# A change to a kernel

A Trainium2 kernel in Tile. Each change is traced through the code before it is run; then its result is given, and at the end why.

## The inputs

From the reference program:

~~~python
D_MODEL = 1024
BATCH = 1
SEQ = 512
DEPTH = 1
N_MIXERS = 3
EPS = 1e-6
ATTN_GROUPS = ((128, 1), (512, 4), (2048, 16))
ATTN_N_GROUPS = len(ATTN_GROUPS)
ATTN_HEADS_PER_GROUP = 8
ATTN_HEAD_DIM = 64
ATTN_BLOCK = 128
ATTN_GROUP_WIDTH = ATTN_HEADS_PER_GROUP * ATTN_HEAD_DIM
ATTN_IN_WIDTH = ATTN_N_GROUPS * 3 * ATTN_GROUP_WIDTH
CONV_CHANNELS = D_MODEL
CONV_WIDTH = 31
HGRN_EXPAND = 128
HGRN_HEADS = D_MODEL // HGRN_EXPAND
HGRN_KEY_DIM = HGRN_HEADS * HGRN_EXPAND
HGRN_HEAD_V = D_MODEL // HGRN_HEADS
HGRN_VALUE_DIM = HGRN_HEADS * HGRN_HEAD_V
HGRN_CHUNK = 64
FFN_HIDDEN = 2816
FFN_CONV_WIDTH = 3
N_ATTN_LAYERS = len(range(0, DEPTH, N_MIXERS))
N_CONV_LAYERS = len(range(1, DEPTH, N_MIXERS))
N_HGRN_LAYERS = len(range(2, DEPTH, N_MIXERS))
MEM_LEN = 256
BLOCK = 128
WINDOW = 128
DA_HEADS = 8
DA_HEAD_DIM = 64
DA_V_DIM = 2 * DA_HEAD_DIM
WA_HEADS = 16
WA_KV_HEADS = 4
WA_HEAD_DIM = 64
XA_HEADS = 4
XA_HEAD_DIM = 256
N_BRANCH = 3
IN_W = sum(IN_WIDTHS)
def setup_inputs(seed=0):
    out = dict(first_inputs(seed))
    for name, value in second_inputs(seed + 1).items():
        if name != "x":
            out[name + "_2"] = value
    return out
def setup_inputs(seed=0):
    import zlib
    import numpy as np
    out = dict(_drawn_inputs(seed))
    spreads = {}
    factors = {'mixer_norm': 5.975,
     'ffn_norm': 2.765,
     'attn_q_gain': 8.0,
     'attn_k_gain': 8.0,
     'mem_norm_g_2': 8.0,
     'da_lambda_q1_2': 2.908,
     'da_subln_g_2': 21.504,
     'wa_sink_2': 64.0,
     'ffn_conv_b': 5.329,
     'da_lambda_k2_2': 5.722,
     'w_wa_o_2': 5.561,
     'ffn_norm_g_2': 8.0,
     'w_router_2': 2.784,
     'w_exp_gate_2': 2.791}
    for name, (base, spread) in spreads.items():
        noise = np.random.default_rng([zlib.crc32(name.encode()), seed]).standard_normal(out[name].shape)
        drawn = base * np.exp(spread * noise) if base else spread * noise
        out[name] = __import__('jax').numpy.asarray(drawn.astype(out[name].dtype))
    for name, factor in factors.items():
        out[name] = (out[name] * factor).astype(out[name].dtype)
    return out
~~~

## The kernel

This version passes the check below. Parts that the changes do not touch are left out, as marked.

~~~python
import math
from contextlib import ExitStack
import numpy as np
import concourse.bacc as _bacc
import concourse.bass as bass
import concourse.tile as tile
from concourse import mybir
from concourse.bass_utils import run_bass_kernel_spmd
F32 = mybir.dt.float32
F32R = mybir.dt.float32r
BF16 = mybir.dt.bfloat16
AF = mybir.ActivationFunctionType
ALU = mybir.AluOpType
AX = mybir.AxisListType
P = 128
S = 512
D = 1024
NT = S // P
KT = D // P
EPS = 1e-6
NEG = -1.0e30
BIG = 3.0e38
FH = 2816
HALF = (slice(0, 64), slice(64, 128))
NF = FH // P
CFG = dict(w2=3, a1=(2, 2, 2, 2, 3, 3), da=(2, 2, 2, 2, 3, 3), wa=(2, 2, 3, 1, 4, 4), xa=(2, 2, 2, 2, 2, 2), gd=(0, 1, 2, 3, 4), gw=(0, 2, 4, 6, 8, 10, 12))
NE = 16
CAP = 64
LAM_INIT = 0.8 - 0.6 * float(np.exp(-0.3 * 0))
def tokens(t):
    return slice(t * P, (t + 1) * P)
class Ctx:
    def __init__(self, nc, tc, ins):
        self.nc, self.tc, self.ins = nc, tc, ins
        self.n = 0
    def uid(self, s):
        self.n += 1
        return f"{s}_{self.n}"
    def pool(self, stack, name, bufs=1, psum=False, dram=False, side=None):
        kw = {}
        if psum:
            kw["space"] = bass.MemoryType.PSUM
        if dram:
            kw["space"] = bass.MemoryType.DRAM
        else:
            kw["reuse_waits"] = "tile"
        if side is not None:
            kw["side"] = side
        return stack.enter_context(self.tc.tile_pool(name=name, bufs=bufs, **kw))
    def t(self, pool, shape, dtype=F32, tag=None, bufs=None):
        kw = {}
        if bufs is not None:
            kw["bufs"] = bufs
        return pool.tile(list(shape), dtype, tag=tag, name=self.uid(tag or "t"), **kw)
    def split(self, hi, lo, src):
        self.nc.scalar.copy(hi, src)
        self.nc.vector.tensor_sub(lo, src, hi.bitcast(F32))
    def weights(self, src, n):
        nc = self.nc
        pool, tag, bufs = self.wf[self.nw % len(self.wf)]
        self.nw += 1
        wf = self.t(pool, [P, self.wn], F32, tag, bufs)[:, 0:n]
        nc.sync.dma_start(wf, src)
        wh = self.t(self.wpool, [P, self.wn], F32R, "wh", self.nwh)[:, 0:n]
        wl = self.t(self.wpool, [P, self.wn], F32R, "wl", self.nwh)[:, 0:n]
        self.split(wh, wl, wf)
        return wh, wl
    def weight_pool(self, pool, wn, nwf, nwh):
        self.wpool, self.wn, self.nwh, self.nw = pool, wn, nwh, 0
        self.wf = [(pool, "wf", nwf)] * nwf
    def stack_k(self, kh, kl, src, scale, view=(lambda z: z, lambda z: z)):
        nc, order = self.nc, view[1]
        for j in range(2):
            own, other = HALF[j], HALF[1 - j]
            sc = scale if isinstance(scale, float) else scale[own]
            v = view[0](src[own])
            nc.scalar.activation(order(kh[own, j]), v, AF.Copy, scale=sc)
            nc.vector.scalar_tensor_tensor(order(kl[own]), v, sc, order(kh[own, j]).bitcast(F32),
                                           ALU.mult, ALU.subtract)
            nc.scalar.copy(kh[other, j], kh[own, j].bitcast(F32))
    def stack_q(self, qs, src, scale, own, view=(lambda z: z, lambda z: z)):
        nc, order = self.nc, view[1]
        for j in range(2):
            sc = scale if isinstance(scale, float) else scale[HALF[j]]
            v = view[0](src[HALF[j]])
            up, low = HALF[own[j]], HALF[1 - own[j]]
            nc.scalar.activation(order(qs[up, j]), v, AF.Copy, scale=sc)
            nc.vector.scalar_tensor_tensor(order(qs[low, j]), v, sc, order(qs[up, j]).bitcast(F32),
                                           ALU.mult, ALU.subtract)
    def scores(self, out, q, kh, kl, own):
        self.nc.tensor.matmul(out, q, kh, start=True, stop=False)
        self.nc.tensor.matmul(out, q[HALF[own]], kl[HALF[own]], start=False, stop=True)
    def move(self, dst, src):
        self.nc.sync.dma_start(dst.bitcast(F32), src.bitcast(F32))
    def mm3(self, out, ah, al, bh, bl, first, last):
        nc = self.nc
        nc.tensor.matmul(out, ah, bh, start=first, stop=False)
        nc.tensor.matmul(out, ah, bl, start=False, stop=False)
        nc.tensor.matmul(out, al, bh, start=False, stop=last)
    def rstd(self, pool, out, ssum, n, width):
        nc = self.nc
        ms = self.t(pool, [P, width], F32, f"ms{width}", 4)
        nc.vector.tensor_scalar(ms, ssum, 1.0 / n, EPS, ALU.mult, ALU.add)
        nc.gpsimd.tensor_tensor(out, ms, self.mhalf[:, 0:width], ALU.pow)
    def norm(self, pool, x, nt, gain):
        nc = self.nc
        for tt in range(nt):
            xn = self.t(pool, [P, D], F32, "xn", 2)
            ss = self.t(pool, [P, 1], F32, "nss", 4)
            nc.scalar.activation(xn, x[:, tt, :], AF.Square, accum_out=ss)
            rs = self.t(pool, [P, 1], F32, "nrs", 4)
            self.rstd(pool, rs, ss, D, 1)
            nc.vector.scalar_tensor_tensor(xn, x[:, tt, :], rs, gain, ALU.mult, ALU.mult)
            yield tt, xn
    def transposed(self, ps, tt, xn, hi, lo, perm=False, tag="t"):
        nc = self.nc
        for k4 in range(0, KT, 4):
            pt = self.t(ps, [P, 512], F32, tag)
            for k in range(4):
                nc.tensor.transpose(
                    pt[:, k * P:(k + 1) * P], xn[:, (k4 + k) * P:(k4 + k + 1) * P], self.ident
                )
            if perm:
                src = pt.rearrange("p (k i r) -> p k r i", k=4, r=4)
                view = lambda z: z[:, k4:k4 + 4, :].rearrange(
                    "p k (r i) -> p k r i", r=4)[:, :, :, 32 * tt:32 * tt + 32]
                for k in range(4):
                    s, h, l = src[:, k], view(hi)[:, k], view(lo)[:, k]
                    self.split(h, l, s)
            else:
                src = pt.rearrange("p (k t) -> p k t", k=4)
                sl = (slice(None), slice(k4, k4 + 4), slice(tt * P, (tt + 1) * P))
                self.split(hi[sl], lo[sl], src)
    def load_x(self, x):
        for tt in range(NT):
            self.nc.sync.dma_start(x[:, tt, :], self.ins["x"][tt * P:(tt + 1) * P, :])
    def gain_row(self, pool, name, tag="gain"):
        g = self.t(pool, [P, D], F32, tag, 1)
        self.nc.sync.dma_start(g, self.ins[name].partition_broadcast(P))
        return g
def attention1(c, oTh, oTl):
    nc, tc, ins = c.nc, c.tc, c.ins
    with ExitStack() as st:
        c.weight_pool(c.pool(st, "a1w", side="right"), 1536, 3, 3)
        sb = c.pool(st, "a1")
        dr = c.pool(st, "a1d", dram=True)
        pg = c.pool(st, "a1pg", CFG["a1"][0], psum=True)
        pss = c.pool(st, "a1ps", CFG["a1"][1], psum=True)
        pst = c.pool(st, "a1pt", CFG["a1"][2], psum=True)
        pso = c.pool(st, "a1po", CFG["a1"][3], psum=True)
        m0 = c.t(sb, [P, 256], F32, "m0")
        nc.sync.dma_start(m0, ins["mask0"])
        m12 = c.t(sb, [P, 256], F32, "m12")
        nc.sync.dma_start(m12, ins["mask12"])
        qg = c.t(sb, [P, 6], F32, "qg")
        nc.sync.dma_start(qg, ins["qkgain"])
        for g in range(3):
            nc.vector.tensor_scalar(qg[:, 2 * g:2 * g + 1], qg[:, 2 * g:2 * g + 1], 0.125, None, ALU.mult)
        hi = c.t(sb, [P, KT, S], F32R, "hTh")
        lo = c.t(sb, [P, KT, S], F32R, "hTl")
        with ExitStack() as s2:
            np_ = c.pool(s2, "a1n")
            gain = c.gain_row(np_, "mixer_norm")
            x = c.t(np_, [P, NT, D], F32, "x0")
            c.load_x(x)
            for tt, xn in c.norm(np_, x, NT, gain):
                c.transposed(pst, tt, xn, hi, lo, perm=True)
        sb = c.pool(st, "a1b")
        def project(p, g):
            ws = [c.weights(ins["w_in_1"][((p * 3 + g) * 2 + h)], 1536) for h in range(2)]
            qk = c.t(sb, [P, 4, 256], F32, "qk", 2)
            vv = c.t(sb, [P, 4, 2, P], F32R, "vv", 3)
            for r in range(4):
                ps = c.t(pg, [P, 512], F32, "g")[:, 0:384]
                for k in range(KT):
                    wh, wl = ws[k // 4]
                    o = (k % 4) * 384
                    tok = slice(r * P, (r + 1) * P)
                    c.mm3(ps, hi[:, k, tok], lo[:, k, tok], wh[:, o:o + 384], wl[:, o:o + 384],
                          k == 0, k == KT - 1)
                sq = c.t(sb, [P, 256], F32, "sq", 2)
                nc.scalar.activation(sq, ps[:, 0:256], AF.Square)
                ss = c.t(sb, [P, 4], F32, "qss", 2)
                nc.vector.tensor_reduce(ss, sq.rearrange("p (h d) -> p h d", h=4), AX.X, ALU.add)
                rs = c.t(sb, [P, 4], F32, "qrs", 2)
                c.rstd(sb, rs, ss, 64, 4)
                nc.vector.tensor_tensor(
                    qk[:, r].rearrange("p (h d) -> p h d", h=4),
                    ps[:, 0:256].rearrange("p (h d) -> p h d", h=4),
                    rs.unsqueeze(2).broadcast_to([P, 4, 64]), ALU.mult)
                pv = ps[:, 256:384].rearrange("p (h d) -> p h d", h=2)
                c.split(vv[:, r, :, 0:64], vv[:, r, :, 64:128], pv)
# ... lines 193 to 301 left out
    nc, ins, x = c.nc, c.ins, c.x
    with ExitStack() as st:
        pg = c.pool(st, "p1g", 4, psum=True)
        for cc in range(2):
# ... lines 306 to 314 left out
def ffn1(c):
    nc, ins, x = c.nc, c.ins, c.x
    NH = NF // 2
    with ExitStack() as st:
        sb = c.pool(st, "f1")
# ... lines 320 to 337 left out
        sb = c.pool(st, "f1b")
        hh = c.t(sb, [P, NH, S], F32R, "hh")
        hl = c.t(sb, [P, NH, S], F32R, "hl")
        for half in range(2):
# ... lines 342 to 376 left out
        return mh, ml
def split_scaled(c, hi, lo, src, scale):
    c.nc.scalar.activation(hi, src, AF.Copy, scale=scale)
    c.nc.vector.scalar_tensor_tensor(lo, src, scale, hi.bitcast(F32), ALU.mult, ALU.subtract)
def keep(c, b, kt, hi, lo):
    c.move(c.oT[b][0][kt], hi)
    c.move(c.oT[b][1][kt], lo)
def gates(c, sb, pg, hi, lo, chunk):
    nc = c.nc
    b, cq = divmod(chunk, 4)
    wh, wl = c.weights(c.ins["gates"][b, cq], 2048)
    for s in range(2):
        ps = c.t(pg, [P, 512], F32, "g")
        for k in range(KT):
            w = slice(k * 256 + s * P, k * 256 + (s + 1) * P)
            c.mm3(ps, wh[:, w], wl[:, w], hi[:, k, :], lo[:, k, :], k == 0, k == KT - 1)
        tg = c.t(sb, [P, S], F32, "tg", 2)
        nc.scalar.activation(tg, ps, AF.Tanh, scale=0.5)
        nc.sync.dma_start(c.gate[b, cq * 2 + s], tg)
def diff_attention(c, hi, lo):
    nc, ins = c.nc, c.ins
    with ExitStack() as st:
        sb = c.pool(st, "da")
# ... lines 400 to 491 left out
    nc, ins = c.nc, c.ins
    with ExitStack() as st:
        sb = c.pool(st, "wa")
# ... lines 495 to 502 left out
        def project(name, n):
            wh, wl = c.weights(ins[name][n], 2048)
            for s in range(2):
                ps = c.t(pg, [P, 512], F32, "g")
                for k in range(KT):
                    w = slice(k * 256 + s * P, k * 256 + (s + 1) * P)
                    c.mm3(ps, wh[:, w], wl[:, w], hi[:, k, :], lo[:, k, :], k == 0, k == KT - 1)
                yield s, ps
        kh = c.t(sb, [P, 4, S], F32R, "kh")
        kl = c.t(sb, [P, 2, S], F32R, "kl")
        for s, ps in project("wa_kv", 0):
            c.stack_k(kh[:, 2 * s:2 * s + 2], kl[:, s], ps, 1.0)
        vw = c.t(sb, [P, NT, 4, P], F32R, "vw")
        wh, wl = c.weights(ins["wa_kv"][1], 2048)
        for tt in range(NT):
# ... lines 518 to 576 left out
def memory_attention(c, hi, lo, mh, ml):
    nc, ins = c.nc, c.ins
    with ExitStack() as st:
        sb = c.pool(st, "xa")
# ... lines 581 to 610 left out
        sb = c.pool(st, "xab")
        for h in range(4):
# ... lines 613 to 623 left out
            for i2 in range(0, NT, 2):
# ... lines 625 to 637 left out
                for k in range(4):
                    nc.tensor.transpose(pt[:, tokens(k)], p[:, tokens(k)], c.ident)
                ah = c.t(sb, [P, 512], F32R, "ah", CFG["xa"][5])
                al = c.t(sb, [P, 512], F32R, "al", CFG["xa"][5])
                c.split(ah, al, pt)
                nc.vector.reciprocal(sm[:, 0, i2:i2 + 2], sm[:, 1, i2:i2 + 2])
                for i in (i2, i2 + 1):
                    po = c.t(pso, [P, 512], F32, "o")[:, 0:256]
                    v = slice(h * 256, (h + 1) * 256)
                    for k in range(2):
                        n = (i - i2) * 2 + k
                        c.mm3(po, ah[:, tokens(n)], al[:, tokens(n)], mv[0][:, k, v], mv[1][:, k, v],
                              k == 0, k == 1)
                    nc.scalar.activation(o[:, i], po, AF.Copy, scale=sm[:, 0, i:i + 1])
            for s in range(2):
                pt = c.t(pst, [P, 512], F32, "t")
                for i in range(NT):
                    nc.tensor.transpose(pt[:, tokens(i)], o[:, i, tokens(s)], c.ident)
                oh = c.t(sb, [P, S], F32R, "oh", 1)
                ol = c.t(sb, [P, S], F32R, "ol", 1)
                c.split(oh, ol, pt)
                keep(c, 2, 2 * h + s, oh, ol)
def merge(c):
    nc, ins, x = c.nc, c.ins, c.x
    with ExitStack() as st:
        sb = c.pool(st, "mg")
        pg = c.pool(st, "mgg", 6, psum=True)
        mg = c.t(sb, [P, KT, S], F32, "mg")
        with ExitStack() as s2:
            sb2 = c.pool(s2, "mg2")
            for b in range(3):
# ... lines 669 to 672 left out
                for cq in range(4):
                    wh, wl = c.weights(ins["w_branch"][b, cq], 2048)
                    for s in range(2):
                        d = cq * 2 + s
                        tg = c.t(sb2, [P, S], F32, "tg", 4)
                        nc.sync.dma_start(tg, c.gate[b, d])
                        po = c.t(pg, [P, 512], F32, "g")
                        for k in range(KT):
                            w = slice(k * 256 + s * P, k * 256 + (s + 1) * P)
                            c.mm3(po, wh[:, w], wl[:, w], oh[:, k, :], ol[:, k, :], k == 0, k == KT - 1)
                        dst = mg[:, d] if b == 0 else tg
                        nc.vector.scalar_tensor_tensor(dst, tg, 1.0, po, ALU.add, ALU.mult)
                        if b:
                            nc.gpsimd.tensor_tensor(mg[:, d], mg[:, d], tg, ALU.add)
        sb = c.pool(st, "mg3")
        mh = c.t(sb, [P, KT, S], F32R, "mh")
        ml = c.t(sb, [P, KT, S], F32R, "ml")
        for d in range(KT):
            split_scaled(c, mh[:, d], ml[:, d], mg[:, d], 0.5)
        for cc in range(2):
            ws = [c.weights(ins["w_out_2"][cc, n], 2048) for n in range(2)]
            for tt in range(NT):
                ps = c.t(pg, [P, 512], F32, "g")
                for k in range(KT):
                    wh, wl = ws[k // 4]
                    w = slice((k % 4) * 512, (k % 4 + 1) * 512)
                    c.mm3(ps, mh[:, k, tokens(tt)], ml[:, k, tokens(tt)], wh[:, w], wl[:, w],
                          k == 0, k == KT - 1)
                xs = x[:, tt, cc * 512:(cc + 1) * 512]
                nc.vector.tensor_add(xs, ps, xs)
def mix2(c, mem, dr):
    with ExitStack() as st:
        c.gate = c.t(dr, [3, KT, P, S], F32, "gate")
        c.oT = [[c.t(dr, [KT, P, S], F32R, f"oT{b}{n}") for n in range(2)] for b in range(3)]
        sb = c.pool(st, "m2")
        hi = c.t(sb, [P, KT, S], F32R, "xTh")
        lo = c.t(sb, [P, KT, S], F32R, "xTl")
        memory_attention(c, hi, lo, *mem)
        diff_attention(c, hi, lo)
        window_attention(c, hi, lo)
    merge(c)
def experts(c, out):
    nc, ins, x = c.nc, c.ins, c.x
    with ExitStack() as st:
        w2 = c.pool(st, "w2", side="right")
        c.wf, c.nw = [(c.wpool, "wf", 3)] * 3 + [(w2, "wf", CFG["w2"])] * CFG["w2"], 0
        sb = c.pool(st, "ex")
        h2 = [c.t(sb, [P, NT, D], F32R, n) for n in ("h2h", "h2l")]
        E = c.t(sb, [P, NT, NE * CAP], F32R, "E")
        posT = c.t(sb, [NE, S], BF16, "posT")
        pick = c.t(sb, [NE, NE], BF16, "pick")
        aff2 = c.t(sb, [P, NT, NE, 2], F32R, "aff2")
        fold = c.t(sb, [P, CAP], F32, "fold")
        nc.sync.dma_start(fold, ins["fold"])
        slot = c.t(sb, [P, 1], F32, "slot")
        nc.sync.dma_start(slot, ins["slot"])
        with ExitStack() as s2:
            rb = c.pool(s2, "rt")
            pst = c.pool(s2, "rtt", 2, psum=True)
            psm = c.pool(s2, "rtm", 1, psum=True)
            tri = c.t(rb, [P, P], BF16, "tri")
            ones = c.t(rb, [P, P], BF16, "ones")
            iota = c.t(rb, [P, CAP], F32, "iota")
            tf = c.t(rb, [P, P], F32, "tf")
            wr = c.t(rb, [P, KT, NE], F32, "wr")
            for d, n in ((tf, "tri"), (iota, "iota"), (wr, "router")):
                nc.sync.dma_start(d, ins[n])
            nc.gpsimd.tensor_copy(tri, tf)
            nc.gpsimd.tensor_copy(pick, c.ident[0:NE, 0:NE])
            nc.vector.memset(ones, 1.0)
            r2 = c.t(rb, [P, KT, 2 * NE], F32R, "r2")
            c.split(r2[:, :, 0:NE], r2[:, :, NE:2 * NE], wr)
            gain = c.gain_row(rb, "ffn_norm_2")
            pl = c.t(psm, [P, NT, 2 * NE], F32, "pl")
            for tt, xn in c.norm(rb, x, NT, gain):
                hT = [c.t(rb, [P, KT, P], F32R, n, 1) for n in ("hTh", "hTl")]
                c.transposed(pst, 0, xn, hT[0], hT[1])
                c.split(h2[0][:, tt], h2[1][:, tt], xn)
                for k in range(KT):
                    nc.tensor.matmul(pl[:, tt], hT[0][:, k], r2[:, k], start=k == 0, stop=False)
                    nc.tensor.matmul(pl[:, tt], hT[1][:, k], r2[:, k], start=False, stop=k == KT - 1)
            lg = c.t(rb, [P, NT, NE], F32, "lg")
            aff = c.t(rb, [P, NT, NE], F32, "aff")
            st4 = c.t(rb, [P, 2, NT], F32, "st4")
            nc.scalar.copy(lg, pl[:, :, NE:2 * NE])
            nc.vector.tensor_add(lg, pl[:, :, 0:NE], lg)
            nc.vector.tensor_reduce(st4[:, 0], lg, AX.X, ALU.max)
            b4 = lambda z: z.unsqueeze(2).broadcast_to([P, NT, NE])
            nc.vector.tensor_tensor(lg, lg, b4(st4[:, 0]), ALU.subtract)
            nc.scalar.activation(aff, lg, AF.Exp)
            nc.vector.tensor_reduce(st4[:, 1], aff, AX.X, ALU.add)
            nc.vector.reciprocal(st4[:, 1], st4[:, 1])
            nc.vector.tensor_tensor(aff, aff, b4(st4[:, 1]), ALU.mult)
            c.split(aff2[:, :, :, 0], aff2[:, :, :, 1], aff)
            work = c.t(rb, [NE, S], F32, "work")
            pt = c.t(pst, [P, 512], F32, "t")
            for tt in range(NT):
                nc.tensor.transpose(pt[0:NE, tokens(tt)], aff[:, tt], c.ident)
            nc.vector.tensor_copy(work, pt[0:NE])
            m8 = c.t(rb, [NE, 8], F32, "m8")
            for _ in range(CAP // 8):
                nc.vector.max(m8, work)
                nc.vector.match_replace(work, m8, work, -1.0)
            nc.vector.tensor_scalar(work, work, 0.0, None, ALU.is_lt)
            sel = c.t(rb, [P, NT, NE], BF16, "sel")
            pt = c.t(pst, [P, 512], F32, "t")
            for tt in range(NT):
                nc.tensor.transpose(pt[:, tt * NE:(tt + 1) * NE], work[:, tokens(tt)], c.ident[0:NE, 0:NE])
            nc.vector.tensor_copy(sel.rearrange("p a e -> p (a e)"), pt[:, 0:NT * NE])
            pp = c.t(psm, [P, NT, NE], F32, "pp")
            for tt in range(NT):
                for b in range(tt + 1):
                    nc.tensor.matmul(pp[:, tt], tri if b == tt else ones, sel[:, b], start=b == 0, stop=b == tt)
            pos = c.t(rb, [P, NT, NE], F32, "pos")
            nc.vector.scalar_tensor_tensor(pos, pp, 1.0, sel, ALU.add, ALU.mult)
            nc.vector.tensor_scalar(pos, pos, 1.0, None, ALU.subtract)
            for tt in range(NT):
                nc.vector.tensor_tensor(
                    E[:, tt].rearrange("p (e c) -> p e c", e=NE),
                    iota.unsqueeze(1).broadcast_to([P, NE, CAP]),
                    pos[:, tt].unsqueeze(2).broadcast_to([P, NE, CAP]), ALU.is_equal)
            pt = c.t(pst, [P, 512], F32, "t")
            for tt in range(NT):
                nc.tensor.transpose(pt[0:NE, tokens(tt)], pos[:, tt], c.ident)
            nc.vector.tensor_copy(posT, pt[0:NE])
        wk = c.pool(st, "exk")
        pau = c.pool(st, "exau", 2, psum=True)
        py = c.pool(st, "exy", 1, psum=True)
        pm = c.pool(st, "exm", 2, psum=True)
        g2 = c.t(wk, [P, NE], F32, "g2")
        pgm = c.t(pm, [P, 512], F32, "m")[0:CAP, 0:2 * NE]
        for e in range(NE):
            for tt in range(NT):
                nc.tensor.matmul(pgm[:, 2 * e:2 * e + 2], E[:, tt, e * CAP:(e + 1) * CAP], aff2[:, tt, e],
                                 start=tt == 0, stop=tt == NT - 1)
        pgv = pgm.rearrange("p (e n) -> p e n", n=2)
        nc.scalar.copy(g2[0:CAP], pgv[:, :, 1])
        nc.vector.tensor_add(g2[0:CAP], pgv[:, :, 0], g2[0:CAP])
        nc.vector.tensor_copy(g2[CAP:P], g2[0:CAP])
        G = 2
        xes = c.r16()
        def gather(e):
            xe = xes[:, e // G % 2].rearrange("p (k e n c) -> p k e n c", k=KT, e=G, n=2)
            for k in range(KT):
                pt = c.t(pm, [P, 512], F32, "m")
                for n in range(2):
                    for tt in range(NT):
                        nc.tensor.matmul(pt[:, n * G * CAP:(n + 1) * G * CAP], h2[n][:, tt, tokens(k)],
                                         E[:, tt, e * CAP:(e + G) * CAP], start=tt == 0, stop=tt == NT - 1)
                nc.scalar.copy(xe[:, k].rearrange("p e n c -> p n e c"),
                               pt[:, 0:2 * G * CAP].rearrange("p (n e c) -> p n e c", n=2, e=G))
            return xe
        ahead = gather(0)
        for e in range(NE):
            if e % G == 0:
                xe = ahead
            xs = lambda k: xe[:, k, e % G].rearrange("p n c -> p (n c)")
            hT = c.t(wk, [P, 16, 2, CAP], F32R, "hT", 1)
            for fc in range(4):
                au = []
                for n, name in enumerate(("exp_gate", "exp_up")):
                    ps = c.t(pau, [P, 512], F32, f"au{n}")
                    for half in range(2):
                        wh, wl = c.weights(ins[name][e, fc, half], 2048)
                        for k in range(4):
                            w = slice(k * 512, (k + 1) * 512)
                            kk = half * 4 + k
                            nc.tensor.matmul(ps, xs(kk), wh[:, w], start=kk == 0, stop=False)
                            nc.tensor.matmul(ps, xs(kk), wl[:, w], start=False, stop=kk == KT - 1)
                    raw = c.t(wk, [P, 512], F32, "raw", 2)
                    nc.scalar.copy(raw, ps)
                    pt = c.t(pm, [P, 512], F32, "m")[:, 0:256]
                    for k in range(4):
                        nc.tensor.matmul(pt[:, k * CAP:(k + 1) * CAP], raw[:, tokens(k)], fold, start=True, stop=True)
                    au.append(pt)
                hs = c.t(wk, [P, 256], F32, "hs", 2)
                nc.scalar.activation(hs, au[0], AF.Silu)
                nc.vector.tensor_mul(hs, au[1], hs)
                f4 = slice(fc * 4, fc * 4 + 4)
                c.split(hT[:, f4, 0], hT[:, f4, 1], hs.rearrange("p (k c) -> p k c", k=4))
            y = c.t(py, [P, D], F32, "y")
            for ch in range(8):
                if ch == 2 and e % G == G - 1 and e + 1 < NE:
                    ahead = gather(e + 1)
                wh, wl = c.weights(ins["exp_down"][e, ch], 2048)
                for k in range(2):
                    f = ch * 2 + k
                    hf = hT[:, f].rearrange("p n c -> p (n c)")
                    for cc in range(2):
                        w = slice(k * D + cc * 512, k * D + cc * 512 + 512)
                        o = y[:, cc * 512:(cc + 1) * 512]
                        nc.tensor.matmul(o, hf, wh[:, w], start=f == 0, stop=False)
                        nc.tensor.matmul(o, hf, wl[:, w], start=False, stop=f == 15)
            yh = c.t(wk, [P, D], F32R, "yh", 1)
            yl = c.t(wk, [P, D], F32R, "yl", 1)
            split_scaled(c, yh, yl, y, g2[:, e:e + 1])
            pt = c.t(pm, [P, 512], F32, "m")
            nc.tensor.matmul(pt, pick[:, e:e + 1].broadcast_to([NE, P]), posT, start=True, stop=True)
            ET = c.t(wk, [P, S], F32R, "ET", 1)
            nc.vector.tensor_scalar(ET, pt, slot, None, ALU.is_equal)
            for tt in range(NT):
                for cc in range(2):
                    pt = c.t(pm, [P, 512], F32, "m")
                    w = slice(cc * 512, (cc + 1) * 512)
                    nc.tensor.matmul(pt, ET[:, tokens(tt)], yh[:, w], start=True, stop=False)
                    nc.tensor.matmul(pt, ET[:, tokens(tt)], yl[:, w], start=False, stop=True)
                    nc.vector.tensor_add(x[:, tt, w], pt, x[:, tt, w])
    with ExitStack() as st:
        sb = c.pool(st, "fin")
        gain = c.gain_row(sb, "final_norm")
        for tt, xn in c.norm(sb, x, NT, gain):
            nc.sync.dma_start(out[tokens(tt), :], xn)
def body(nc, tc, ins, out, stop=None):
    c = Ctx(nc, tc, ins)
    with ExitStack() as st:
        cp = c.pool(st, "const")
        c.ident = c.t(cp, [P, P], F32, "ident")
        nc.sync.dma_start(c.ident, ins["ident"])
        c.mhalf = c.t(cp, [P, 16], F32, "mhalf")
        nc.vector.memset(c.mhalf, -0.5)
        rp = c.pool(st, "r16", side="right")
        c.r16 = lambda: c.t(rp, [P, 2, 2048], F32R, "r16", 1)
        oT = c.r16()
        oTh, oTl = (oT[:, n].rearrange("p (k s) -> p k s", k=4) for n in range(2))
        attention1(c, oTh, oTl)
        c.weight_pool(c.pool(st, "w", side="right"), 2048, 3, 3)
        c.x = c.t(c.pool(st, "x"), [P, NT, D], F32, "x")
        c.load_x(c.x)
        project1(c, oTh, oTl)
        mem = None
        if stop != "attn1":
            mem = ffn1(c)
        if stop not in ("attn1", "ffn1"):
            mix2(c, mem, c.pool(st, "oTd", dram=True))
        if stop is None:
            experts(c, out)
        else:
            for tt in range(NT):
                nc.sync.dma_start(out[tt * P:(tt + 1) * P, :], c.x[:, tt, :])
def layouts(a):
    f = lambda z: np.ascontiguousarray(np.asarray(z, np.float32))
    o = {}
    o["x"] = f(a["x"]).reshape(S, D)
    i = np.arange(P)
    o["ident"] = np.eye(P, dtype=np.float32)
    q, k = i[:, None], np.arange(256)[None, :]
    o["mask0"] = np.where((k >= q) & (k - P <= q), 0.0, NEG).astype(np.float32)
    k1 = i[None, :]
    o["mask12"] = np.concatenate(
        [np.where(k1 <= q, 0.0, NEG), np.where((k1 <= q) & ((q - k1) % 4 == 0), 0.0, NEG)], 1
    ).astype(np.float32)
    o["qkgain"] = f(np.stack([np.tile(np.asarray(a[n])[0, g], 2) for g in range(3)
                              for n in ("attn_q_gain", "attn_k_gain")], 1))
    o["mixer_norm"] = f(a["mixer_norm"]).reshape(D)
    w = f(a["attn_w_in"]).reshape(2, 4, P, 3, 3, 4, P)
    o["w_in_1"] = f(w.transpose(5, 3, 0, 2, 1, 4, 6)).reshape(24, P, 1536)
    o["w_out_1"] = f(f(a["attn_w_out"]).reshape(4, P, 2, 512).transpose(2, 1, 0, 3)).reshape(2, P, 2048)
    o["ffn_norm"] = f(a["ffn_norm"]).reshape(D)
    w = np.concatenate([f(a["ffn_conv_w"])[0], f(a["ffn_conv_b"])], 0)
    o["conv"] = f(w.reshape(4, 2, NF, P).transpose(3, 2, 1, 0))
    w = f(a["ffn_w_up"]).reshape(KT, P, 2, NF, P)
    o["ffn_up"] = f(w.transpose(3, 1, 0, 2, 4)).reshape(NF, P, 2048)
    w = f(a["ffn_w_down"]).reshape(NF, P, 2, 512)
    o["ffn_down"] = f(w.transpose(2, 1, 0, 3))
    o["mem"] = f(a["mem_2"]).reshape(256, D)
    for n in ("attn_norm", "mem_norm", "ffn_norm"):
        o[n + "_2" if n != "mem_norm" else n] = f(a[n + "_g_2"]).reshape(D)
    o["lambdas"] = f(np.stack([np.asarray(a[f"da_lambda_{n}_2"])[0] for n in ("q1", "k1", "q2", "k2")]))
    o["subln"] = f(a["da_subln_g_2"]).reshape(P, 1)
    o["sink"] = f(a["wa_sink_2"]).reshape(16)
    dist = np.abs(i[:, None] - (np.arange(896)[None] - 384)).astype(np.float32)
    sl = np.exp2(-8.0 * np.arange(1, 9, dtype=np.float32) / 8).astype(np.float32)
    o["alibi"] = -(sl[:, None, None] * dist)
    dist = np.abs(i[:, None] - (np.arange(384)[None] - P)).astype(np.float32)
    sl = np.exp2(-8.0 * np.arange(1, 17, dtype=np.float32) / 16).astype(np.float32)
    o["band"] = np.where(dist <= P, -(sl[:, None, None] * dist), np.float32(NEG)).astype(np.float32)
    w = f(a["w_in_2"])[0]
    offs = np.cumsum([0, 1024, 1024, 1024, 1024, 256, 256, 1024, 3072])
    cut = [w[:, offs[n]:offs[n + 1]] for n in range(8)]
    def stationary(z):
        return f(z.reshape(KT, P, -1, 256).transpose(2, 1, 0, 3)).reshape(-1, P, 2048)
    def moving(z):
        return f(z.reshape(2, 4, P, -1, 512).transpose(3, 0, 2, 1, 4)).reshape(-1, 2, P, 2048)
    qk = np.stack([cut[0].reshape(D, 8, P), cut[1].reshape(D, 8, P)], 2)
    o["da_qk"] = stationary(qk.reshape(D, 2048))
    o["da_v"] = moving(cut[2])
    o["wa_q"] = stationary(cut[3])
    o["wa_kv"] = np.concatenate([stationary(cut[4]), stationary(cut[5])])
    o["xa_q"] = stationary(cut[6])
    o["gates"] = stationary(cut[7]).reshape(3, 4, P, 2048)
    o["w_branch"] = np.stack([stationary(f(a[n])[0]) for n in ("w_da_o_2", "w_wa_o_2", "w_xa_o_2")])
    o["w_out_2"] = moving(f(a["w_out_2"])[0])
    w = f(a["w_mem_kv_2"])[0]
    o["mem_k"] = stationary(w[:, :D])
    o["mem_v"] = moving(w[:, D:])
    o["router"] = f(f(a["w_router_2"]).reshape(KT, P, NE).transpose(1, 0, 2))
    o["final_norm"] = f(a["final_norm_g_2"])
    o["tri"] = np.triu(np.ones((P, P), np.float32), 1)
    o["iota"] = np.tile(np.arange(CAP, dtype=np.float32), (P, 1))
    o["slot"] = (np.arange(P) % CAP).astype(np.float32).reshape(P, 1)
    o["fold"] = np.tile(np.eye(CAP, dtype=np.float32), (2, 1))
    for n in ("gate", "up"):
        w = f(a[f"w_exp_{n}_2"]).reshape(NE, 2, 4, P, 4, 512)
        o["exp_" + n] = f(w.transpose(0, 4, 1, 3, 2, 5)).reshape(NE, 4, 2, P, 2048)
    w = f(a["w_exp_down_2"]).reshape(NE, 8, 2, P, D)
    o["exp_down"] = f(w.transpose(0, 1, 3, 2, 4)).reshape(NE, 8, P, 2048)
    return o
def kernel(**inputs):
    arrays = layouts(inputs)
    nc = _bacc.Bacc("TRN2", target_bir_lowering=False, num_devices=1)
    ins = {
        n: nc.dram_tensor(n, v.shape, mybir.dt.from_np(v.dtype), kind="ExternalInput").ap()
        for n, v in arrays.items()
    }
    out = nc.dram_tensor("out_0_dram", (S, D), F32, kind="ExternalOutput").ap()
    with tile.TileContext(nc, schedule_with_timeline_sim=True) as tc:
        body(nc, tc, ins, out)
    nc.finalize()
    r = run_bass_kernel_spmd(nc, [arrays], core_ids=[0])
    return r.results[0]["out_0_dram"].reshape(1, S, D)
~~~

## The check

Each version is built for the chip and then run in the instruction-level simulator with its race detector on. The run must end, and the outputs must be finite and agree with the reference within bounds. A version can fail by a data race, a semaphore race, a deadlock, NaN or inf, wrong values, a read of memory that it has not written, or a refusal by the build. The simulator fills memory that was never written with NaN and refuses most reads of bytes that still belong to an earlier tile. Tile gives a tile its slot at its first write; tiles of one tag take their slots in the order in which the code first writes them, while other ready work may be reordered; a deadlock over slots is found when the kernel is built.

## Change 1, to the kernel above

~~~diff
--- before.py
+++ after.py
@@ -23,7 +23,7 @@
 FH = 2816
 HALF = (slice(0, 64), slice(64, 128))
 NF = FH // P
-CFG = dict(w2=3, a1=(2, 2, 2, 2, 3, 3), da=(2, 2, 2, 2, 3, 3), wa=(2, 2, 3, 1, 4, 4), xa=(2, 2, 2, 2, 2, 2), gd=(0, 1, 2, 3, 4), gw=(0, 2, 4, 6, 8, 10, 12))
+CFG = dict(w2=6, native=(), padd=(0, 1, 2, 3), a1=(2, 2, 2, 2, 3, 3), da=(2, 2, 2, 2, 3, 3), wa=(2, 2, 3, 1, 4, 4), xa=(2, 2, 2, 2, 2, 2), gd=(0, 1, 2, 3, 4), gw=(0, 2, 4, 6, 8, 10, 12))
 NE = 16
 CAP = 64
 LAM_INIT = 0.8 - 0.6 * float(np.exp(-0.3 * 0))
@@ -65,6 +65,12 @@
         wl = self.t(self.wpool, [P, self.wn], F32R, "wl", self.nwh)[:, 0:n]
         self.split(wh, wl, wf)
         return wh, wl
+    def native(self, src, n):
+        pool, tag, bufs = self.wf[self.nw % len(self.wf)]
+        self.nw += 1
+        wf = self.t(pool, [P, self.wn], F32, tag, bufs)[:, 0:n]
+        self.nc.sync.dma_start(wf, src)
+        return wf
     def weight_pool(self, pool, wn, nwf, nwh):
         self.wpool, self.wn, self.nwh, self.nw = pool, wn, nwh, 0
         self.wf = [(pool, "wf", nwf)] * nwf
@@ -102,10 +108,10 @@
         ms = self.t(pool, [P, width], F32, f"ms{width}", 4)
         nc.vector.tensor_scalar(ms, ssum, 1.0 / n, EPS, ALU.mult, ALU.add)
         nc.gpsimd.tensor_tensor(out, ms, self.mhalf[:, 0:width], ALU.pow)
-    def norm(self, pool, x, nt, gain):
+    def norm(self, pool, x, nt, gain, out=None):
         nc = self.nc
         for tt in range(nt):
-            xn = self.t(pool, [P, D], F32, "xn", 2)
+            xn = self.t(pool, [P, D], F32, "xn", 2) if out is None else out[:, tt]
             ss = self.t(pool, [P, 1], F32, "nss", 4)
             nc.scalar.activation(xn, x[:, tt, :], AF.Square, accum_out=ss)
             rs = self.t(pool, [P, 1], F32, "nrs", 4)
@@ -717,11 +723,12 @@
         w2 = c.pool(st, "w2", side="right")
         c.wf, c.nw = [(c.wpool, "wf", 3)] * 3 + [(w2, "wf", CFG["w2"])] * CFG["w2"], 0
         sb = c.pool(st, "ex")
-        h2 = [c.t(sb, [P, NT, D], F32R, n) for n in ("h2h", "h2l")]
-        E = c.t(sb, [P, NT, NE * CAP], F32R, "E")
+        h2 = c.t(sb, [P, NT, D], F32, "h2")
+        pos = c.t(sb, [P, NT, NE], F32, "pos")
+        aff = c.t(sb, [P, NT, NE], F32, "aff")
+        iota = c.t(sb, [P, CAP], F32, "iota")
         posT = c.t(sb, [NE, S], BF16, "posT")
         pick = c.t(sb, [NE, NE], BF16, "pick")
-        aff2 = c.t(sb, [P, NT, NE, 2], F32R, "aff2")
         fold = c.t(sb, [P, CAP], F32, "fold")
         nc.sync.dma_start(fold, ins["fold"])
         slot = c.t(sb, [P, 1], F32, "slot")
@@ -732,7 +739,6 @@
             psm = c.pool(s2, "rtm", 1, psum=True)
             tri = c.t(rb, [P, P], BF16, "tri")
             ones = c.t(rb, [P, P], BF16, "ones")
-            iota = c.t(rb, [P, CAP], F32, "iota")
             tf = c.t(rb, [P, P], F32, "tf")
             wr = c.t(rb, [P, KT, NE], F32, "wr")
             for d, n in ((tf, "tri"), (iota, "iota"), (wr, "router")):
@@ -744,15 +750,13 @@
             c.split(r2[:, :, 0:NE], r2[:, :, NE:2 * NE], wr)
             gain = c.gain_row(rb, "ffn_norm_2")
             pl = c.t(psm, [P, NT, 2 * NE], F32, "pl")
-            for tt, xn in c.norm(rb, x, NT, gain):
-                hT = [c.t(rb, [P, KT, P], F32R, n, 1) for n in ("hTh", "hTl")]
+            for tt, xn in c.norm(rb, x, NT, gain, h2):
+                hT = [c.t(rb, [P, KT, P], F32R, n, 2) for n in ("hTh", "hTl")]
                 c.transposed(pst, 0, xn, hT[0], hT[1])
-                c.split(h2[0][:, tt], h2[1][:, tt], xn)
                 for k in range(KT):
                     nc.tensor.matmul(pl[:, tt], hT[0][:, k], r2[:, k], start=k == 0, stop=False)
                     nc.tensor.matmul(pl[:, tt], hT[1][:, k], r2[:, k], start=False, stop=k == KT - 1)
             lg = c.t(rb, [P, NT, NE], F32, "lg")
-            aff = c.t(rb, [P, NT, NE], F32, "aff")
             st4 = c.t(rb, [P, 2, NT], F32, "st4")
             nc.scalar.copy(lg, pl[:, :, NE:2 * NE])
             nc.vector.tensor_add(lg, pl[:, :, 0:NE], lg)
@@ -763,7 +767,6 @@
             nc.vector.tensor_reduce(st4[:, 1], aff, AX.X, ALU.add)
             nc.vector.reciprocal(st4[:, 1], st4[:, 1])
             nc.vector.tensor_tensor(aff, aff, b4(st4[:, 1]), ALU.mult)
-            c.split(aff2[:, :, :, 0], aff2[:, :, :, 1], aff)
             work = c.t(rb, [NE, S], F32, "work")
             pt = c.t(pst, [P, 512], F32, "t")
             for tt in range(NT):
@@ -783,49 +786,51 @@
             for tt in range(NT):
                 for b in range(tt + 1):
                     nc.tensor.matmul(pp[:, tt], tri if b == tt else ones, sel[:, b], start=b == 0, stop=b == tt)
-            pos = c.t(rb, [P, NT, NE], F32, "pos")
             nc.vector.scalar_tensor_tensor(pos, pp, 1.0, sel, ALU.add, ALU.mult)
             nc.vector.tensor_scalar(pos, pos, 1.0, None, ALU.subtract)
-            for tt in range(NT):
-                nc.vector.tensor_tensor(
-                    E[:, tt].rearrange("p (e c) -> p e c", e=NE),
-                    iota.unsqueeze(1).broadcast_to([P, NE, CAP]),
-                    pos[:, tt].unsqueeze(2).broadcast_to([P, NE, CAP]), ALU.is_equal)
             pt = c.t(pst, [P, 512], F32, "t")
             for tt in range(NT):
                 nc.tensor.transpose(pt[0:NE, tokens(tt)], pos[:, tt], c.ident)
             nc.vector.tensor_copy(posT, pt[0:NE])
         wk = c.pool(st, "exk")
         pau = c.pool(st, "exau", 2, psum=True)
-        py = c.pool(st, "exy", 1, psum=True)
+        py = c.pool(st, "exy", 2, psum=True)
         pm = c.pool(st, "exm", 2, psum=True)
-        g2 = c.t(wk, [P, NE], F32, "g2")
-        pgm = c.t(pm, [P, 512], F32, "m")[0:CAP, 0:2 * NE]
-        for e in range(NE):
-            for tt in range(NT):
-                nc.tensor.matmul(pgm[:, 2 * e:2 * e + 2], E[:, tt, e * CAP:(e + 1) * CAP], aff2[:, tt, e],
-                                 start=tt == 0, stop=tt == NT - 1)
-        pgv = pgm.rearrange("p (e n) -> p e n", n=2)
-        nc.scalar.copy(g2[0:CAP], pgv[:, :, 1])
-        nc.vector.tensor_add(g2[0:CAP], pgv[:, :, 0], g2[0:CAP])
-        nc.vector.tensor_copy(g2[CAP:P], g2[0:CAP])
         G = 2
         xes = c.r16()
         def gather(e):
+            E = c.t(wk, [P, NT, G, CAP], F32, "E", 1)
+            nc.vector.tensor_tensor(
+                E, iota.unsqueeze(1).unsqueeze(1).broadcast_to([P, NT, G, CAP]),
+                pos[:, :, e:e + G].unsqueeze(3).broadcast_to([P, NT, G, CAP]), ALU.is_equal)
+            Es = E.rearrange("p t e c -> p t (e c)")
             xe = xes[:, e // G % 2].rearrange("p (k e n c) -> p k e n c", k=KT, e=G, n=2)
-            for k in range(KT):
+            xn = c.t(wk, [P, D], F32, "xnat", 1)
+            for cc in range(2):
                 pt = c.t(pm, [P, 512], F32, "m")
-                for n in range(2):
-                    for tt in range(NT):
-                        nc.tensor.matmul(pt[:, n * G * CAP:(n + 1) * G * CAP], h2[n][:, tt, tokens(k)],
-                                         E[:, tt, e * CAP:(e + G) * CAP], start=tt == 0, stop=tt == NT - 1)
-                nc.scalar.copy(xe[:, k].rearrange("p e n c -> p n e c"),
-                               pt[:, 0:2 * G * CAP].rearrange("p (n e c) -> p n e c", n=2, e=G))
-            return xe
+                w = slice(cc * 512, (cc + 1) * 512)
+                for tt in range(NT):
+                    nc.tensor.matmul(pt, Es[:, tt], h2[:, tt, w], start=tt == 0, stop=tt == NT - 1)
+                nc.scalar.copy(xn[:, w], pt)
+            for k4 in range(0, KT, 4):
+                pt = c.t(pm, [P, 512], F32, "m")
+                for k in range(4):
+                    nc.tensor.transpose(pt[:, tokens(k)], xn[:, tokens(k4 + k)], c.ident)
+                ks = slice(k4, k4 + 4)
+                pv = pt.rearrange("p (k e c) -> p k e c", k=4, e=G)
+                c.split(xe[:, ks, :, 0], xe[:, ks, :, 1], pv)
+            pt = c.t(pm, [P, 512], F32, "m")
+            for tt in range(NT):
+                nc.tensor.matmul(pt[:, 0:G], Es[:, tt], aff[:, tt, e:e + G], start=tt == 0, stop=tt == NT - 1)
+            g2 = c.t(wk, [P, G], F32, "g2", 2)
+            for j in range(G):
+                for half in HALF:
+                    nc.vector.tensor_copy(g2[half, j:j + 1], pt[HALF[j], j:j + 1])
+            return xe, g2
         ahead = gather(0)
         for e in range(NE):
             if e % G == 0:
-                xe = ahead
+                xe, g2 = ahead
             xs = lambda k: xe[:, k, e % G].rearrange("p n c -> p (n c)")
             hT = c.t(wk, [P, 16, 2, CAP], F32R, "hT", 1)
             for fc in range(4):
@@ -833,6 +838,13 @@
                 for n, name in enumerate(("exp_gate", "exp_up")):
                     ps = c.t(pau, [P, 512], F32, f"au{n}")
                     for half in range(2):
+                        if (fc, n, half) in CFG["native"]:
+                            wf = c.native(ins[name][e, fc, half], 2048)
+                            for k in range(4):
+                                kk = half * 4 + k
+                                nc.tensor.matmul(ps, xs(kk).bitcast(F32), wf[:, k * 512:(k + 1) * 512],
+                                                 start=kk == 0, stop=kk == KT - 1)
+                            continue
                         wh, wl = c.weights(ins[name][e, fc, half], 2048)
                         for k in range(4):
                             w = slice(k * 512, (k + 1) * 512)
@@ -850,33 +862,31 @@
                 nc.vector.tensor_mul(hs, au[1], hs)
                 f4 = slice(fc * 4, fc * 4 + 4)
                 c.split(hT[:, f4, 0], hT[:, f4, 1], hs.rearrange("p (k c) -> p k c", k=4))
-            y = c.t(py, [P, D], F32, "y")
-            for ch in range(8):
-                if ch == 2 and e % G == G - 1 and e + 1 < NE:
-                    ahead = gather(e + 1)
-                wh, wl = c.weights(ins["exp_down"][e, ch], 2048)
-                for k in range(2):
-                    f = ch * 2 + k
-                    hf = hT[:, f].rearrange("p n c -> p (n c)")
-                    for cc in range(2):
-                        w = slice(k * D + cc * 512, k * D + cc * 512 + 512)
-                        o = y[:, cc * 512:(cc + 1) * 512]
-                        nc.tensor.matmul(o, hf, wh[:, w], start=f == 0, stop=False)
-                        nc.tensor.matmul(o, hf, wl[:, w], start=False, stop=f == 15)
-            yh = c.t(wk, [P, D], F32R, "yh", 1)
-            yl = c.t(wk, [P, D], F32R, "yl", 1)
-            split_scaled(c, yh, yl, y, g2[:, e:e + 1])
             pt = c.t(pm, [P, 512], F32, "m")
             nc.tensor.matmul(pt, pick[:, e:e + 1].broadcast_to([NE, P]), posT, start=True, stop=True)
             ET = c.t(wk, [P, S], F32R, "ET", 1)
             nc.vector.tensor_scalar(ET, pt, slot, None, ALU.is_equal)
-            for tt in range(NT):
-                for cc in range(2):
+            for cc in range(2):
+                y = c.t(py, [P, 512], F32, "y")
+                for f4 in range(4):
+                    if cc == 0 and f4 == 2 and e % G == G - 1 and e + 1 < NE:
+                        ahead = gather(e + 1)
+                    wh, wl = c.weights(ins["exp_down"][e, cc, f4], 2048)
+                    for k in range(4):
+                        f = f4 * 4 + k
+                        hf = hT[:, f].rearrange("p n c -> p (n c)")
+                        w = slice(k * 512, (k + 1) * 512)
+                        nc.tensor.matmul(y, hf, wh[:, w], start=f == 0, stop=False)
+                        nc.tensor.matmul(y, hf, wl[:, w], start=False, stop=f == 15)
+                yh = c.t(wk, [P, 512], F32R, "yh", 2)
+                yl = c.t(wk, [P, 512], F32R, "yl", 2)
+                split_scaled(c, yh, yl, y, g2[:, e % G:e % G + 1])
+                for tt in range(NT):
                     pt = c.t(pm, [P, 512], F32, "m")
-                    w = slice(cc * 512, (cc + 1) * 512)
-                    nc.tensor.matmul(pt, ET[:, tokens(tt)], yh[:, w], start=True, stop=False)
-                    nc.tensor.matmul(pt, ET[:, tokens(tt)], yl[:, w], start=False, stop=True)
-                    nc.vector.tensor_add(x[:, tt, w], pt, x[:, tt, w])
+                    xs_ = x[:, tt, cc * 512:(cc + 1) * 512]
+                    nc.tensor.matmul(pt, ET[:, tokens(tt)], yh, start=True, stop=False)
+                    nc.tensor.matmul(pt, ET[:, tokens(tt)], yl, start=False, stop=True)
+                    (nc.gpsimd if tt in CFG["padd"] else nc.vector).tensor_tensor(xs_, pt, xs_, ALU.add)
     with ExitStack() as st:
         sb = c.pool(st, "fin")
         gain = c.gain_row(sb, "final_norm")
@@ -974,8 +984,8 @@
     for n in ("gate", "up"):
         w = f(a[f"w_exp_{n}_2"]).reshape(NE, 2, 4, P, 4, 512)
         o["exp_" + n] = f(w.transpose(0, 4, 1, 3, 2, 5)).reshape(NE, 4, 2, P, 2048)
-    w = f(a["w_exp_down_2"]).reshape(NE, 8, 2, P, D)
-    o["exp_down"] = f(w.transpose(0, 1, 3, 2, 4)).reshape(NE, 8, P, 2048)
+    w = f(a["w_exp_down_2"]).reshape(NE, 4, 4, P, 2, 512)
+    o["exp_down"] = f(w.transpose(0, 4, 1, 3, 2, 5)).reshape(NE, 2, 4, P, 2048)
     return o
 def kernel(**inputs):
     arrays = layouts(inputs)
~~~

### Trace

**Step 1. The hunks.**
- `CFG`: `w2` 3 to 6 (slots of tag `wf` in pool `w2`); new `native=()`, `padd=(0, 1, 2, 3)`.
- `native`: new loader without a split, on tag `wf`.
- `norm`: optional `out`; `xn` becomes `out[:, tt]`.
- Pool `ex`: `h2` one F32 tile; `pos`, `aff`, `iota` move in; `E`, `aff2` leave.
- Pool `rt`: `iota`, `aff`, `pos` allocations removed; norm writes `h2`; `hTh`/`hTl` get 2 slots; the splits into `h2` and `aff2` and the `E` loop go.
- `exy` goes to 2 slots; the `pgm`/`g2` block goes.
- `gather`: builds `E`, `xnat`, `xe` and `g2` for each pair, through five tiles of tag `m`.
- Gate/up loop: `native` branch.
- Down loop: `ET` moves ahead, `cc` becomes the outer loop, `y` is [P, 512], `yh`/`yl` have 2 slots, and the add into `x` picks its engine by `padd`.
- `layouts`: `exp_down` becomes (NE, 2, 4, P, 2048).

**Step 2. `native`.** `(fc, n, half) in ()` is false on every trip, so neither the branch nor the loader is traced.

**Step 3. `norm` into `h2`.** Is `h2[:, tt]` written before it is read? `activation(xn, x[:, tt, :], AF.Square, ...)` writes it, then `scalar_tensor_tensor(xn, ...)` overwrites it with the normed rows, for tt = 0..3. `c.transposed` reads it afterwards, and `gather(0)` comes after the whole loop. `pos`, `aff` and `iota` are written by `tensor_scalar(pos, ...)`, `activation(aff, ...)` and the DMA `(iota, "iota")`. All three now live in `sb`, which is still open when `s2` closes. Calls of `norm` without `out` keep tag `xn`.

**Step 4. SBUF space, per partition.** One `wf` slot is 2048 × 4 = 8 KiB, so `w2` grows from 24 to 48 KiB. `ex` loses two `h2` halves (32 KiB) and `E` (16 KiB) and gains `h2` (16 KiB), a net 32 KiB less.
- Held throughout: `const` about 0.6, `r16` 16, `w` 9 × 8 = 72, `x` 16, `w2` 48, `ex` about 18.1. Sum about 170.7 KiB.
- Router phase: `hT` 4 × 4 = 16, `gain` 4, `work` 2, `r2` 1, small tiles about 2.5; the two `xn` slots are gone. Total about 196 KiB.
- Expert phase: `E` 2, `xnat` 4, `hT` 8, `raw` 4, `hs` 2, `ET` 2, `yh`/`yl` 8. Total about 201 KiB.

About 208 KiB is usable, so roughly 7 KiB remain. Whether `project1` or `ffn1` leave a pool open is in lines left out; against the passing version both phases shrink (router: +24 −32 +8 −8; experts: +24 −32 +6).

**Step 5. PSUM banks.** `pau`: tags `au0`, `au1` × 2 = 4 banks. `py`: 2 × one bank of 512 fp32 = 2, where it was one tile of two banks. `pm`: 2. The total is 8 of 8.

**Step 6. Values in `gather`.** For e = 0, `E[p, t, j, c]` is 1 where `pos[p, t, j] == c`. `Es[:, tt]` is [128 tokens, 128 columns], column j·64 + c. `matmul(pt, Es[:, tt], h2[:, tt, w])` puts slot (j, c) on partition j·64 + c, accumulated over tt = 0..3 with `start=tt == 0`, both operands F32. Both halves of `xn` are copied out before the transposes. For k4 = 0 and 4, `pt[:, tokens(k)]` holds feature rows against (e c) columns, 4 × 2 × 64 = 512, matching `pv`; the split writes n = 0 and n = 1 of `xe` for all eight k. `xs(k)` reads (n c) as before. The last call is `gather(14)`, from e = 13, slice 14:16, inside NE.

**Step 7. `g2`.** `pt[:, 0:2]` holds, at row j·64 + c and column j', the affinity for expert e + j' of the token in that slot. `pt[HALF[j], j]` is the diagonal block, copied to both halves of `g2[:, j]`. All four [64, 1] pieces are written, from the two columns that the matmul wrote. Each copy has one input, in PSUM, so the hang of two SBUF inputs in different quadrants cannot arise here.

**Step 8. Slots.** Can a tag wait on a reader that comes later?
- `g2` has 2 slots. `gather(2)` is traced at e = 1, cc = 0, f4 = 2, while the first `g2` is still to be read by `split_scaled` at e = 1; it takes the second slot. `gather(4)` at e = 3 reuses the first, last read at e = 1.
- `E` and `xnat` have 1 slot and are read only within their own `gather`.
- Tag `m`: the `ET` tile is released by `tensor_scalar(ET, pt, ...)` before the down loop; each tile in `gather` has its readers traced directly after its matmuls.
- `xes` half `e // 2 % 2`: `gather(2)` writes half 1 while e = 1 has read half 0.
- The open group on `y` sits in a `py` bank, so a `start=True` on an `m` bank clears none of its bits.

No cycle forms.

**Step 9. `exp_down`.** Axes (e, f4, k, p, cc, col) transposed by (0, 4, 1, 3, 2, 5) give (e, cc, f4, p, k, col). `ins["exp_down"][e, cc, f4]` at columns k·512 holds hidden rows (f4·4 + k)·128 + p, which is `f = f4 * 4 + k`. The group starts at f = 0 and stops at f = 15 for each cc. The indices agree.

**Step 10. The add into `x`.** The line is `(nc.gpsimd if tt in CFG["padd"] else nc.vector).tensor_tensor(xs_, pt, xs_, ALU.add)`. With `padd=(0, 1, 2, 3)` and tt in 0..3, every trip chooses `nc.gpsimd`. Which memory holds `pt`? `pt = c.t(pm, [P, 512], F32, "m")`, and `pm = c.pool(st, "exm", 2, psum=True)`: PSUM. The removed line ran on `nc.vector`. The Trainium skill, "PSUM — Partial Sum Buffer", states that GpSimd has no read or write port to PSUM and that the verifier of the compiler back end rejects any GpSimd instruction with a PSUM operand. The engine is named explicitly, so Tile's routing of `nc.any` does not apply. No copy to SBUF stands between `matmul(pt, ET[:, tokens(tt)], yl, ...)` and this add. The first such instruction is at e = 0, cc = 0, tt = 0, and 16 × 2 × 4 = 128 of them are traced. By contrast, the GpSimd add in `merge` reads `mg` and `tg`, both from SBUF pools.

**Step 11. Weighing.** Steps 2 to 9 close on the printed lines, but for the left-out lines that step 4 names; a shortage of SBUF space there would also be a refusal. Step 10 finds an operand that is illegal for its engine, independent of schedule and data, and it is met at the build, before any simulation could show a race, a stale read or a wrong value. The forecast is that the build refuses the kernel for a GpSimd instruction that reads PSUM.

Verdict before the run: the build refuses it (chance of passing: 2 in 100).

### Result

The version was refused by the build.

~~~text
ValueError: I-13900 (InstTensorTensor): ins[0], tensor 'm_2399_13897', is in PSUM, which the Pool engine (nc.gpsimd) cannot read or write, and the compiler refuses it. Issue this instruction on nc.vector or nc.scalar, or give it a tensor in SBUF
  line 999, in kernel: body(nc, tc, ins, out)
  line 918, in body: experts(c, out)
  line 889, in experts: (nc.gpsimd if tt in CFG["padd"] else nc.vector).tensor_tensor(xs_, pt, xs_, ALU.add)
~~~

## Trying a fix

Step 10 found this: `m_2399_13897`, ins[0] of I-13900, is its `pt` of pool `exm`, read by `nc.gpsimd` at line 889. A repair that keeps the add on GpSimd must supply an SBUF operand; a ScalarE copy does so and keeps `padd`. Other printed `nc.gpsimd` operands are in SBUF.

~~~diff
--- before.py
+++ after.py
@@ -887,5 +887,10 @@
                     nc.tensor.matmul(pt, ET[:, tokens(tt)], yh, start=True, stop=False)
                     nc.tensor.matmul(pt, ET[:, tokens(tt)], yl, start=False, stop=True)
-                    (nc.gpsimd if tt in CFG["padd"] else nc.vector).tensor_tensor(xs_, pt, xs_, ALU.add)
+                    if tt in CFG["padd"]:
+                        raw = c.t(wk, [P, 512], F32, "raw", 2)
+                        nc.scalar.copy(raw, pt)
+                        nc.gpsimd.tensor_tensor(xs_, raw, xs_, ALU.add)
+                    else:
+                        nc.vector.tensor_add(xs_, pt, xs_)
     with ExitStack() as st:
         sb = c.pool(st, "fin")
~~~

GpSimd now reads only `raw` and `x`, both in SBUF, and the fp32 copy keeps the values. Tag `raw` already has two slots of this shape, so no space is added. Each copy is followed by its only reader, so the slot order forms no cycle. What remains is a fault that the early refusal hid: the SBUF total of about 201 KiB, with some pools in left-out lines, or a scheduling or value fault in the new `gather`. Chance of passing: 87 in 100.

The patched version passed the check.

The run confirms that an SBUF copy between the matmul and the GpSimd add removes the refusal, and that the kernel then stays within bounds; it was not run on a chip. The patch cures the fault and keeps the adds on GpSimd. It gives up the direct read of PSUM: each add first needs a ScalarE copy, which shares the two `raw` slots with the gate/up evacuation. VectorE reading `pt` directly was the other place to mend. The `else` branch is never traced here.

## Why change 1 failed

The rule is that GpSimd can neither read nor write PSUM, so a matmul result has to be moved to SBUF by ScalarE or VectorE before GpSimd may use it. It comes from the Trainium skill, "PSUM — Partial Sum Buffer", and the build enforces it. Before the change the same add read the same kind of tile and was legal because it ran on VectorE, which may take one tensor input from PSUM. The build refuses the failing version, so no program of it exists and nothing reaches a chip.

The trace in hindsight. Step 10 decided it and its finding holds. One clause of it did not hold as written: 128 is the number of such adds that the loops call for, but tracing stopped at the refusal, so they were not all traced. Step 4 rested on left-out lines, since whether `project1` or `ffn1` leave a pool open is not printed. The patched version adds no tag and no slot, so its pass settles that doubt and those of steps 5 to 9 for the check: `w2=6` fits in SBUF, the 8 PSUM banks suffice, no slot cycle forms, and `gather`, `g2` and the new `exp_down` layout give values within bounds. The `native` path of step 2 stays untraced, so the pass says nothing of it.

To carry over. When a change moves an instruction to `nc.gpsimd`, directly or through a configuration switch, evaluate the switch and follow each operand back to its pool: a tile from a pool opened with `psum=True` is illegal on that engine.
